# A change to a kernel

A Trainium2 kernel in raw Bass. Each change is traced through the code before it is run; then its result is given, and at the end why.

## The inputs

From the reference program:

~~~python
D_MODEL = 1024
BATCH = 1
SEQ = 256
DEPTH = 2
D_MIX = D_MODEL
HEAD_DIM = 64
RET_HEADS = 4
RET_WIDTH = RET_HEADS * HEAD_DIM
RET_CHUNK = 128
ROPE_BASE = 10000.0
NSA_HEADS = 8
NSA_KV_HEADS = 2
NSA_GROUP = NSA_HEADS // NSA_KV_HEADS
NSA_WIDTH = NSA_HEADS * HEAD_DIM
NSA_KV_WIDTH = NSA_KV_HEADS * HEAD_DIM
CMP_LEN = 32
CMP_STRIDE = 16
SEL_LEN = 64
N_SELECT = 16
WINDOW = 512
NSA_QBLOCK = 64
N_BRANCH = 3
FORCE_SCORE = 1.0e4
LRU_WIDTH = D_MIX - RET_WIDTH - NSA_WIDTH
LRU_BLOCKS = 4
LRU_BLOCK_DIM = LRU_WIDTH // LRU_BLOCKS
CONV_WIDTH = 4
LRU_C = 8.0
DEEPNORM_ALPHA = (2.0 * DEPTH) ** 0.25
DEEPNORM_BETA = (8.0 * DEPTH) ** -0.25
LN_EPS = 1e-5
IN_SIZES = (RET_WIDTH,) * 4 + (NSA_WIDTH,) + (NSA_KV_WIDTH,) * 6 + (NSA_WIDTH, NSA_HEADS * N_BRANCH, LRU_WIDTH, LRU_WIDTH)
D_IN = sum(IN_SIZES)
IN_SPLIT_POINTS = tuple(int(v) for v in np.cumsum(IN_SIZES)[:-1])
N_MIXERS = 2
DSW_GROUPS = ((128, 1), (512, 4), (2048, 16))
DSW_N_GROUPS = len(DSW_GROUPS)
def setup_inputs(seed=0):
    out = dict(first_inputs(seed))
    for name, value in second_inputs(seed + 1).items():
        if name != "x":
            out[name + "_2"] = value
    return out
def setup_inputs(seed=0):
    import zlib
    import numpy as np
    out = dict(_drawn_inputs(seed))
    spreads = {}
    factors = {'nsa_cmp_pos': 4.6,
     'lru_conv_b': 4.727,
     'lru_b_a': 8.0,
     'lru_b_x': 8.0,
     'norm_mix_2': 6.167,
     'norm_ffn_2': 3.516,
     'a_q_gain_2': 8.0,
     'a_k_gain_2': 8.0,
     'b_q_gain_2': 8.0,
     'b_k_gain_2': 8.0}
    for name, (base, spread) in spreads.items():
        noise = np.random.default_rng([zlib.crc32(name.encode()), seed]).standard_normal(out[name].shape)
        drawn = base * np.exp(spread * noise) if base else spread * noise
        out[name] = __import__('jax').numpy.asarray(drawn.astype(out[name].dtype))
    for name, factor in factors.items():
        out[name] = (out[name] * factor).astype(out[name].dtype)
    return out
~~~

## The kernel

This version passes the check below. Parts that the changes do not touch are left out, as marked.

~~~python
import math
from contextlib import ExitStack
import numpy as np
import concourse.bass as bass
from concourse import mybir
S = 256
TT = S // 128
D = 1024
KD = D // 128
HD = 64
LAYERS = 2
D_IN = 3352
D_FF = 4096
RET_HEADS, NSA_HEADS, NSA_GROUPS, DSW_GROUPS, DSW_HEADS, MOBA_HEADS = 4, 8, 2, 3, 8, 16
N_CMP = 15
# ... lines 16 to 24 left out
def shape_constants():
# ... lines 26 to 36 left out
    seen = (np.arange(16)[None, :] * 16 + 31 <= tok[:, None]) & (np.arange(16)[None, :] < N_CMP)
# ... lines 38 to 81 left out
def build(nc, dram, out):
# ... lines 83 to 141 left out
        before = sum(d["last"] for d in BLOCKS[:b])
# ... lines 143 to 152 left out
    STG0 = [0, 8, None, 16]
# ... lines 154 to 168 left out
    with ctx:
        def sb(name, shape, dt=F):
            return ctx.enter_context(nc.sbuf_tensor(name, shape, dt))
        def sem(name):
            return ctx.enter_context(nc.semaphore(name))
# ... lines 174 to 229 left out
        def cut(at, n, pattern=None, **sizes):
# ... lines 231 to 233 left out
        R = TT * PW
# ... lines 235 to 241 left out
        nT = cut(R, 3072, "p (c n) -> p c n", c=12)
        R += 3072
        blk = cut(R, 1024, "p (v m n) -> p v m n", v=2, m=16)
# ... lines 245 to 253 left out
        BLK, CW, LRU_T = R - 4864, R - 3840, R - 1792
# ... lines 255 to 263 left out
        cmp_pos = cut(LRU_T, 32, "p (v m) -> p v m", v=2)
# ... lines 265 to 319 left out
        pos_in = sem("pos_in")
        decay_in = sem("decay_in")
        ln_in = sem("ln_in")
        y_ready = sem("y_ready")
        ln_norm = sem("ln_norm")
        ln_fs_done = sem("ln_fs_done")
        scaled_done = sem("scaled_done")
        at_ps = sem("at_ps")
        at_hi = sem("at_hi")
        at_lo = sem("at_lo")
        vec_sb = sem("vec_sb")
        vec_out = sem("vec_out")
        bias_in = [sem(f"bias_in{i}") for i in range(4)]
        shared_bank = sem("shared_bank")
        fold_ps = sem("fold_ps")
        fold_a = sem("fold_a")
        fold_d = sem("fold_d")
        stg_ps = sem("stg_ps")
        stg_a = sem("stg_a")
        stg_d = sem("stg_d")
        rot_done = sem("rot_done")
        rs_ps = sem("rs_ps")
        rs_sb = sem("rs_sb")
        ro_ps = sem("ro_ps")
        ro_feat = sem("ro_feat")
        ro_feat_sb = sem("ro_feat_sb")
        rv_centred = sem("rv_centred")
# ... lines 347 to 352 stand in the diff
        cmp_kv_used = sem("cmp_kv_used")
        gate_factors = sem("gate_factors")
        cmp_s = sem("cmp_s")
        cmp_rows = sem("cmp_rows")
        cmp_rows_sb = sem("cmp_rows_sb")
        cmp_l = sem("cmp_l")
        cmp_p = sem("cmp_p")
        cmp_t = sem("cmp_t")
        cmp_pt = sem("cmp_pt")
        cmp_weighted = sem("cmp_weighted")
        s_ready = sem("s_ready")
        ttr_done = sem("ttr_done")
        p_ready = sem("p_ready")
        p_scaled = sem("p_scaled")
        pair_ps = sem("pair_ps")
        pair_hi = sem("pair_hi")
        pair_lo = sem("pair_lo")
        t_ready = sem("t_ready")
        pt_a = sem("pt_a")
        pt_d = sem("pt_d")
        o_ready = sem("o_ready")
        held_done = sem("held_done")
        lru_x = sem("lru_x")
        lru_xc = sem("lru_xc")
        lru_z = sem("lru_z")
        ret_done = sem("ret_done")
        lru_th = sem("lru_th")
# ... lines 380 to 382 left out
        lru_v2 = sem("lru_v2")
        lru_m = sem("lru_m")
        lru_y = sem("lru_y")
        h_done = sem("h_done")
        low_out = sem("low_out")
        hh_done = sem("hh_done")
        hl_done = sem("hl_done")
        qk_norm = sem("qk_norm")
        ssq_done = sem("ssq_done")
        rstd_done = sem("rstd_done")
        x_new = sem("x_new")
        out_done = sem("out_done")
        lam_abs = sem("lam_abs")
        lam_e = sem("lam_e")
        dve_step = sem("dve_step")
        small_in = sem("small_in")
        lru_in = sem("lru_in")
        gate_in = sem("gate_in")
        FOLD_BANK = [ps_mid[:, 512 * i:512 * i + 512] for i in range(5)] + [ps7]
        def bias_of(u):
            if u >= DSW_HEADS:
                return bias_T[:, S * (u % 4):S * (u % 4) + S]
            return bias_T[:, 768 * (u % 4):768 * (u % 4) + 768] if u % 4 < 2 else y[:, u % 4 - 2, 0:768]
        def folded(q, i, at):
            c0 = 1536 * (1 - q) + 256 * i + (0, 128, 1024)[at]
            step = (512, 512, 128)[at]
            return [c0 + step * j for j in range(2)], spread_columns(c0, step)
# ... lines 410 to 415 stand in the diff
            if u % 4 < 2:
                return turned_view(NSA_P + 384 * (u % 4) + at, 128)
            return y_turn[:, u % 4 - 2, 256 + at:384 + at]
        def dil_weights_turn(u, at):
            s = u % 6
            return turned_view(DIL_P + 1152 * s + at, 128) if s < 4 else tables_turn[:, 1152 * (s - 4) + at:1152 * (s - 4) + at + 128]
        def nsa_turned(u):
            return nsa_PT[u % 4 if u < 14 else u - 10]
        def nsa_scores(u):
            at = ((ps5, ps7) if u // 2 == 1 else (ps23[:, 0:512], ps23[:, 512:1024]))[u % 2]
            return at[:, 0:S], at[:, S:384]
        def nsa_gate(i):
            return proj[:, i, COL["ng"]:COL["ng"] + 512]
        def dil_weights(u):
            s = u % 6
            return dil_P[:, s, :] if s < 4 else tables[:, 1152 * (s - 4):1152 * (s - 4) + 1152]
        def dil_scores(e):
            return ps_mid[:, 1280 * e:1280 * e + 768], ps_mid[:, 1280 * e + 768:1280 * e + 1152]
        NEEDS = {"in0": X0, "out0": Y0, "in1": X1, "out1": Y1, "dsw": DSW_U, "dswo": DSW_Y,
                 "up0": FFN0_U, "moba": MOBA_U, "mobao": MOBA_Y, "up1": FFN1_U}
        def bank_of(a, i):
            return act_bank[i]
        def qk_block(b):
            if BLOCKS[b]["name"] == "dsw":
                i = b - FIRST["dsw"]
                return i, sq[i]
            i = (0, 1, None, 2, 3, None)[b - FIRST["moba"]]
# ... lines 443 to 464 left out
        def tiles(b, half):
            leads = b in (FIRST["out0"], FIRST["out1"]) and half == 0
            return Y_ORDER if leads else list(range(BLOCKS[b]["kts"]))
        def stage_count(ph, p, i):
            n = len(stage_plan(ph, p))
            return STG0[ph] + n * p + n
# ... lines 471 to 500 left out
        def _(sp):
            def x_pair(i):
                sp.dma_start(first_acts(i), dram["x_features"][:, 2 * i:2 * i + 2, :].rearrange("p k n -> p (k n)")).then_inc(x_in[i], 16)
            x_pair(0)
            for c, (b, j) in enumerate(CHUNKS):
                d = BLOCKS[b]
                r0 = d["row0"] + 512 * j
                if c < HEAD:
                    for k in range(4):
                        sp.dma_start(w_raw[:, c, k, :], d["w"][r0 + 128 * k:r0 + 128 * k + 128, d["c0"]:d["c0"] + 512]).then_inc(first_in[4 * c + k], 16)
                        if k % 2 and 4 * c + k < KD - 1:
                            x_pair(2 * c + k // 2 + 1)
                    continue
                if c >= RAW:
                    sp.wait_ge(w_lo_done, split_count(c - RAW))
                for c0, at, n in pieces(b):
                    src = d["w"][r0:r0 + 512, c0:c0 + n].rearrange("(k p) n -> p k n", p=128)
                    sp.dma_start(w_raw[:, c % RAW, :, at:at + n], src).then_inc(w_arrived[c % RAW], 16)
            rows = out[0].rearrange("(t p) d -> p t d", p=128)
            for half in range(2):
                sp.wait_ge(acc_free[half], free_count(NB) - 1)
            sp.dma_start(rows[:, :, 0:512], x[:, :, 0:512]).then_inc(out_done, 16)
            for half in range(2):
                sp.wait_ge(acc_free[half], free_count(NB))
                sp.dma_start(rows[:, half, 512:1024], x[:, half, 512:1024]).then_inc(out_done, 16)
            sp.wait_ge(out_done, 16 * 3)
        @block.gpsimd
        def _(pool):
# ... lines 529 to 534 stand in the diff
                    pool.wait_ge(lru_y, l)
                    pool.wait_ge(ret_done, l)
                    compression_weights(l)
                    pool.wait_ge(x_new, TT * l)
                pool.dma_start(cmp_pos[:, :, :], dram["nsa_cmp_pos"][l]).then_inc(pos_in, 16)
                if l == 0:
                    pool.wait_ge(vec_sb, 1)
                    pool.dma_start(bias_vec[0:24], vec[0:24, 0, :]).then_inc(vec_out, 16)
                    pool.dma_start(bias_vec[24:40], vec[0:16, 1, :]).then_inc(vec_out, 16)
                if l == 0:
                    b = FIRST[f"in{l}"] + 1
                    for half in range(2):
                        pool.wait_ge(acc_free[half], free_count(b) + 1)
                    compression_weights(l)
                    for e in range(2):
# ... lines 550 to 555 stand in the diff
            with nc.allow_non_contiguous_dma(reason="vectors of one element per partition"):
                pool.dma_start(bias_rows[0:24], dram["bias_rows"]).then_inc(rows_in, 16)
                pool.dma_start(allowed[0:24], dram["c_allowed"]).then_inc(allowed_in, 16)
                pool.wait_ge(w_hi_done, split_count(HEAD))
                pool.dma_start(ident[:, :], dram["c_ident"]).then_inc(ident_in, 16)
                pool.dma_start(lru_v[:, :, :, :], dram["lru_vectors"]).then_inc(lru_in, 16)
                pool.dma_start(conv_w[:, :, :, :], dram["lru_conv_w"]).then_inc(lru_in, 16)
                for dst, src in ((rope, "c_rope"), (causal, "c_causal"), (cmp_mask, "c_cmp_mask"), (cmp_any, "c_cmp_any"),
                                 (head_of, "c_head_of"), (half_of, "c_half_of"), (rep, "c_rep"), (eyes, "c_eyes")):
                    n = len(dst.shape)
                    pool.dma_start(dst[tuple([slice(None)] * n)], dram[src]).then_inc(consts_in, 16)
                compression_operands(0)
                pool.dma_start(qk_g[:, :], dram["qk_gains"]).then_inc(small_in, 16)
                pool.dma_start(norm_g[:, :, :], dram["norm_gains"]).then_inc(small_in, 16)
                for half in range(2):
                    pool.wait_ge(acc_free[half], free_count(FIRST["in0"] + 4))
                pool.dma_start(decay[:, :, :], dram["c_decay"]).then_inc(decay_in, 16)
                for l in range(LAYERS):
                    if l:
                        compression_operands(l)
                    pool.wait_ge(ret_done, l + 1)
                    if l == 0:
                        for t in range(TT):
                            pool.dma_start(x[:, t, :], dram["x"][0, 128 * t:128 * t + 128, :]).then_inc(x_rows, 16)
                    pool.wait_ge(lru_y, l + 1)
                    for i, nm in enumerate(("ln_g", "ln_b")):
                        pool.dma_start(ln_v[i], dram[nm][l].partition_broadcast(128)).then_inc(ln_in, 16)
                    pool.dma_start(ln_f[:, :, :], dram["ln_features"][l]).then_inc(ln_in, 16)
                for u in range(DSW_HEADS + MOBA_HEADS):
# ... lines 585 to 595 left out
                    if u < DSW_HEADS:
                        src = bass.AP(bias_vec.tensor, u * 384, [[1, 128], [8 * 384, 3], [1, S]])
                        dst = bias_of(u).rearrange("p (g n) -> p g n", g=3)
                    else:
                        src = bass.AP(bias_vec.tensor, (24 + u - DSW_HEADS) * 384, [[1, 128], [1, S]])
# ... lines 601 to 604 left out
        def _(pe):
# ... lines 606 to 665 left out
            def feature_steps(b, j):
# ... lines 667 to 672 left out
                for f in range(4):
# ... lines 674 to 676 left out
                    cols = slice(128 * f, 128 * f + 128)
# ... lines 678 to 692 left out
            def hidden_steps(b, j):
                c = CHUNK0[b] + j
                begins = b in (FIRST["up0"], FIRST["up1"])
                for f in range(4):
# ... lines 697 to 701 left out
                    cols = slice(128 * f, 128 * f + 128)
# ... lines 703 to 805 left out
            def retention_scores(l, heads):
                pe.wait_ge(stg_a, STG0[l] // 2 + 4)
                pe.wait_ge(stg_d, STG0[l] // 2 + 4)
# ... lines 809 to 834 left out
            def nsa_pair_scores(l, p):
                c, br = p // 2, p % 2
                if p == 0:
                    pe.wait_ge(stg_a, STG0[l] // 2 + 3)
                    pe.wait_ge(stg_d, STG0[l] // 2 + 2)
                elif p > 1:
                    pe.wait_ge(ttr_done, UNIT0[l] + (2 if p == 2 else 2 * p))
                if p == 1:
                    pe.wait_ge(stg_d, STG0[l] // 2 + 3)
                q = [nT[64 * e:64 * e + 64, c, :] for e in range(2)]
                k = [nT[64 * e:64 * e + 64, 8 + br, :] for e in range(2)]
# ... lines 846 to 887 left out
            def staged(ph, p):
                s = STG0[ph] + len(stage_plan(ph, p)) * (p + 1)
                pe.wait_ge(stg_a, s // 2)
                pe.wait_ge(stg_d, s // 2)
# ... lines 892 to 904 left out
            def dil_pair_scores(p):
# ... lines 906 to 912 left out
                for g in range(3):
                    for e in range(2):
                        o = dil_scores(e)[0][:, S * g:S * g + S]
                        mm = pe.matmul(o.rearrange("p (t n) -> p t n", t=2), q(e, g, 1), k(e, g, slice(0, 2)), start=True, stop=True)
# ... lines 917 to 1093 left out
                        block_scores(BLOCK_SCORES[u])
                for _ in rest:
                    pass
                for half in range(2):
                    tokens(o, half, (6,))
                tokens(o + 1, 0, (4, 5))
                for half in range(2):
                    tokens(o, half, (7,))
                tokens(o + 1, 0, (6, 7))
                tokens(o + 1, 1, (4,))
                residual_acts("mobao", 0)
                tokens(o + 1, 1, (5, 6, 7))
            def nsa_transposes(l, chunks, before):
                for half in range(2):
                    pe.wait_ge(acc_free[half], free_count(FIRST[f"in{l}"] + before))
                if l == 0:
                    pe.wait_ge(vec_sb, 1)
                for c in chunks:
                    for q in range(4 if c < 4 else 2):
                        i, t = q // 2, q % 2
                        if c >= 4:
                            src = proj_turn(t, COL[("nks", "nkw")[c - 4]])
                        elif c < 2:
                            src = proj_turn(t, COL["nq"] + 128 * (2 * c + i))
                        else:
                            src = turned_view(TWICE + 512 * t + 256 * (c - 2) + 128 * i, 128)
                        mm = turn(nsa_bank[c], 128 * q, src)
# ... lines 1121 to 1127 stand in the diff
                for m in range(16):
                    for v in range(2):
                        g = 32 * (2 * v + m % 2)
                        mm = pe.matmul(ps7[g:g + 32, 64 * v:64 * v + 64], blk[:, v, m, :], cw[:, v, m, :], start=m < 2, stop=m >= 14)
                mm.then_inc(cmp_raw, 1)
            def compressed_operands(l):
                pe.wait_ge(cmp_tok, l + 1)
                pe.matmul(ps7[:, 0:32], k_c2[0:64].rearrange("p c n -> p (c n)"), eyes[:, :], start=True, stop=True)
                pe.matmul(ps7[:, 64:128], rep[:, :], v_c[0:64], start=True, stop=True).then_inc(cmp_kv, 1)
            def compressed_scores(l):
                pe.wait_ge(cmp_kv_used, l + 1)
                for p in range(4):
                    mm = pe.matmul(ps7[32 * p:32 * p + 32, 256:512], k_bd.rearrange("p e n -> p (e n)"), nT[:, p, :], start=True, stop=True)
                mm.then_inc(cmp_rows, 1)
            def compressed_scores_turned(l):
                pe.wait_ge(cmp_rows_sb, l + 1)
                for t in range(TT):
                    mm = turn(ps7, 128 * t, turned_view(BLK + 768 + 128 * t, 128))
                mm.then_inc(cmp_s, 1)
            def compressed_transposes(l):
                pe.wait_ge(cmp_weighted, l + 1)
                for t in range(TT):
                    mm = turn(ps7, 128 * t, turned_view(BLK + 768 + 128 * t, 128))
                mm.then_inc(cmp_t, 1)
            def compressed_output(l, i):
                pe.wait_ge(cmp_pt, l + 1)
                for c in (2 * i, 2 * i + 1):
# ... lines 1155 to 1167 left out
            def hybrid(l):
# ... lines 1169 to 1193 left out
                between = {6: lambda: compressed_transposes(l), 11: lambda: retention_output(l)}
# ... lines 1195 to 1197 left out
                for u in range(16):
# ... lines 1199 to 1203 left out
                    if u in between:
                        between[u]()
# ... lines 1206 to 1237 left out
        def _(act):
# ... lines 1239 to 1253 left out
            def take(b, half):
# ... lines 1255 to 1262 left out
                if d["use"] == "proj" and d["c0"] == COL["nkc"] and d["name"].startswith("in"):
                    sums_of = ps[at][:, 0:256]
                    act.activation(twice[:, half, :].rearrange("p (h e n) -> p h e n", h=4, e=2),
                                   bass.AP(sums_of.tensor, sums_of.offset, [sums_of.ap[0], [64, 4], [0, 2], [1, 64]]), ACT.Copy)
# ... lines 1267 to 1346 left out
            def acts_hi(a, kts, gain=None, chunks=None, free=True):
                if a and free:
                    act.wait_ge(acc_ready, 2 * last_block[USED_BY[a - 1]] + 2)
                for i in range(kts // 2) if chunks is None else chunks:
                    act.wait_ge(at_ps, TRANS0[a] + i + 1)
                    to = operands(a, i)[0]
                    for k in range(2):
                        ins = act.activation(to[:, k, :], act_bank[i][:, S * k:S * k + S], ACT.Copy,
                                             scale=norm_g[:, gain, 2 * i + k:2 * i + k + 1])
                    ins.then_inc(at_hi, 1)
# ... lines 1357 to 1362 left out
            def normalized_scaled(l, t):
# ... lines 1364 to 1368 left out
                for i in (2 * t, 2 * t + 1):
# ... lines 1370 to 1372 left out
                    for k in range(4):
                        kt = 4 * (i % 2) + k
                        ins = act.activation(y[:, i % 2, 128 * k:128 * k + 128], act_bank[i][:, 128 * k:128 * k + 128],
                                             ACT.Identity, bias=gs[:, 1, kt:kt + 1], scale=gs[:, 0, kt:kt + 1])
                    ins.then_inc(scaled_done, 1)
# ... lines 1378 to 1380 left out
            def units(ph, n, hooks={}, start=None, front={}):
                weights = nsa_weights if ph < 2 else lambda u: block_P[:, u % 4, :]
                PT = nsa_turned if ph < 2 else lambda u: big_PT[:, u % 4, :]
                def staged(p):
                    plan = stage_plan(ph, p)
                    for i, (bank, gs, c) in enumerate(plan):
                        if c == 0:
                            act.wait_ge(stg_ps, stage_count(ph, p, i))
                            g = gs[0]
                            act.activation(stage[:, p % 2, 2 * g:2 * g + 2 * len(gs):2, :],
                                           bank[:, 0:S * len(gs)].rearrange("p (g n) -> p g n", n=S), ACT.Copy,
                                           scale=qk_gain[:, 1:2]).then_inc(stg_a, 1)
# ... lines 1393 to 1412 left out
                if start == "both":
# ... lines 1414 to 1508 left out
            def block_attention():
                f = FIRST["moba"]
                after_half(f + 2, 0)
                units(3, MOBA_HEADS, start="stage")
                take(f + 2, 1)
                units(3, MOBA_HEADS, start="first")
                units(3, MOBA_HEADS, start="second")
                units(3, MOBA_HEADS, start="second pair")
                splits(f + 2, 1)
                take(f + 3, 0)
                def hook7():
                    take(f + 5, 0)
                    splits(f + 4, 1)
                units(3, MOBA_HEADS, {0: lambda: splits(f + 3, 0), 1: lambda: splits(f + 3, 1), 2: lambda: splits(f + 4, 0), 3: lambda: (take(f + 4, 0), take(f + 4, 1)), 5: lambda: splits(f + 4, 1), 6: lambda: splits(f + 5, 0), 9: lambda: splits(f + 5, 1),
                                       12: lambda: splits(f + 6, 0)},
                      front={1: lambda: take(f + 3, 1), 8: lambda: (take(f + 5, 0), take(f + 5, 1))})
                pair_high(7)
            def nsa_transposed(l, c):
                act.wait_ge(stg_ps, STG0[l] + c + 1)
                at, k = ((0, 2), None, (4, 2), None, (8, 1))[c]
                act.activation(nT[:, at:at + k, :].rearrange("p c n -> p (c n)"), nsa_bank[c][:, 0:S * k], ACT.Copy,
                               scale=HD ** -0.5 if c == 0 else 1.0).then_inc(stg_a, 1)
            def lru_exponentials():
                act.wait_ge(lam_abs, 1)
                act.activation(lam_exp[:, :], lam_exp[:, :], ACT.Exp, scale=-1.0).then_inc(lam_e, 1)
            def hybrid(l):
                gemms(f"in{l}", 2)
                b = FIRST[f"in{l}"] + 2
                act.wait_ge(vec_out, 32)
                nsa_transposed(l, 0)
                if l == 0:
                    splits(b - 1, 1)
                take(b, 0)
                take(b, 1)
# ... lines 1543 to 1550 stand in the diff
                        act.wait_ge(acc_free[half], free_count(b + 4))
                    act.activation(y[:, :, 0:256], proj[:, :, COL["rg"]:COL["rg"] + 256], ACT.Tanh, scale=0.5).then_inc(tanh_done, 1)
                def hook1():
                    take(b + 1, 0)
                    take(b + 1, 1)
                def hook5():
                    take(b + 2, 0)
                    take(b + 2, 1)
                def front6():
                    act.wait_ge(cmp_t, l + 1)
                    act.activation(cmp_PT, ps7[:, 0:256], ACT.Copy).then_inc(cmp_pt, 1)
                def hook6():
                    splits(b + 2, 1)
                def front4():
                    act.wait_ge(cmp_l, l + 1)
                    act.activation(cmp_L, cmp_L, ACT.Exp).then_inc(cmp_p, 1)
                def hook7():
                    lru_gates(l)
                def front8():
                    act.wait_ge(o_ready, 2 * l + 1)
                    act.activation(held, ps6[:, :], ACT.Copy).then_inc(held_done, 1)
                def hook8():
                    take(b + 3, 0)
                    act.wait_ge(stg_ps, STG0[l] + 7)
                    act.activation(ret_T[:, 0:2, :].rearrange("p c n -> p (c n)"), ps7[:, :], ACT.Copy).then_inc(stg_a, 1)
                    splits(b + 3, 0)
                def hook9():
                    lru_decay(l)
# ... lines 1579 to 1592 left out
                units(l, 16, {0: lambda: splits(b + 1, 0), 1: hook1, 2: lambda: splits(b + 1, 1), 3: lambda: splits(b + 2, 0), 5: hook5,
# ... lines 1594 to 1630 left out
            def square_sums(i):
# ... lines 1632 to 1634 left out
                for t in range(TT):
                    if i == 0:
                        act.wait_ge(x_new, TT * (LAYERS - 1) + t + 1)
                    ins = act.activation(y[:, t, :], x[:, t, :], ACT.Square, accum_out=rms_sum[:, t:t + 1])
                ins.then_inc(ssq_done, 1)
# ... lines 1640 to 1649 left out
                split_hi(c)
            for l in range(LAYERS):
                hybrid(l)
                for t in range(TT):
                    splits(FIRST[f"out{l}"] + t, 0)
                    splits(FIRST[f"out{l}"] + t, 1)
                    if t:
                        take(FIRST[("in1", "dsw")[l]], 0)
                    normalized_scaled(l, t)
            gemms("dsw", 6, begin=lambda: square_sums(0))
            dilated()
            gemms("dswo", also={(1, 0): lambda: acts_hi(FFN0_U, KD, 2, (0, 1), False)})
            gemms("up0", also={(0, 0): lambda: residual_rest(FFN0_U, 2, 1)})
            gemms("down0", also={(7, 0): lambda: acts_hi(MOBA_U, KD, 1, (0, 1), False)})
            gemms("moba", 2, also={(0, 0): lambda: residual_rest(MOBA_U, 1, 2)})
            block_attention()
            o = FIRST["mobao"]
            splits(o, 1)
            acts_hi(FFN1_U, KD, 3, (0, 1), False)
            splits(o + 1, 0)
            splits(o + 1, 1)
            gemms("up1", also={(0, 0): lambda: residual_rest(FFN1_U, 3, 3)})
            gemms("down1")
        @block.vector
        def _(dve):
            steps = [0]
            def done(ins):
# ... lines 1677 to 1684 stand in the diff
                dve.wait_ge(w_hi_done, split_count(c))
                hi = w_hi[:, c % RING, :, 0:n]
                lo = w_lo[:, c % RING, :, 0:n]
                dve.tensor_tensor(lo, w_raw[:, c % RAW, :, 0:n], hi.bitcast(F), ALU.subtract).then_inc(w_lo_done, 1)
            def rsqrt(v, scale, eps, o):
                n = v.shape[-1]
                at = st if n <= 16 else block_st
                m, a, c = at[:, 2, 0:n], at[:, 3, 0:n], at[:, 4, 0:n]
                s = 0.75 ** 0.5
                done(dve.tensor_scalar(m, v, scale, eps, ALU.mult, ALU.add))
                done(dve.tensor_scalar(o.bitcast(I32), m.bitcast(I32), -0.5, float(0x5EB759DF), ALU.mult, ALU.add))
                done(dve.tensor_tensor(a, o, o, ALU.mult))
                done(dve.scalar_tensor_tensor(out=c, in0=a, scalar=4.0 * s, in1=m, op0=ALU.mult, op1=ALU.mult))
                done(dve.scalar_tensor_tensor(out=a, in0=c, scalar=-10.0 / 3.0 * s, in1=c, op0=ALU.add, op1=ALU.mult))
                done(dve.scalar_tensor_tensor(out=o, in0=a, scalar=3.75, in1=o, op0=ALU.add, op1=ALU.mult))
                done(dve.tensor_tensor(a, o, o, ALU.mult))
                done(dve.scalar_tensor_tensor(out=c, in0=a, scalar=-0.5, in1=m, op0=ALU.mult, op1=ALU.mult))
                done(dve.scalar_tensor_tensor(out=o, in0=c, scalar=1.5, in1=o, op0=ALU.add, op1=ALU.mult))
            def rsqrt_column(v, eps, o):
                m, a, c = st[:, 2, 0:1], st[:, 3, 0:1], st[:, 4, 0:1]
                sg, k = 0.5948897004127502, 1.5894495248794556
                done(dve.tensor_scalar(m, v, sg, sg * eps, ALU.mult, ALU.add))
                done(dve.tensor_scalar(o.bitcast(I32), m.bitcast(I32), -0.5, float(1594320208 - 2 ** 31), ALU.mult, ALU.add))
                done(dve.tensor_scalar(c, o, o, m, ALU.mult, ALU.mult))
                done(dve.scalar_tensor_tensor(out=a, in0=c, scalar=-10.0 / 3.0 * sg, in1=c, op0=ALU.add, op1=ALU.mult))
                done(dve.scalar_tensor_tensor(out=o, in0=a, scalar=5.0 * sg * sg, in1=o, op0=ALU.add, op1=ALU.mult))
                done(dve.tensor_scalar(c, o, o, m, ALU.mult, ALU.mult))
                done(dve.scalar_tensor_tensor(out=o, in0=c, scalar=-k, in1=o, op0=ALU.add, op1=ALU.mult))
            def take(b, half):
# ... lines 1714 to 1742 left out
                elif d["use"] == "qk" and half == 1:
# ... lines 1744 to 1746 left out
                    heads = [spread(rstd[:, i, 0:1], [(1, 2), (0, 8)]) for i in range(2)]
# ... lines 1748 to 1751 left out
                    dve.tensor_tensor(v, v, spread(st[:, 6, 0:1], [(8, 2), (1, 8), (0, HD)]), ALU.mult).then_inc(qk_norm, 1)
                if d["use"] == "relu2":
# ... lines 1754 to 1757 left out
                    both = t.rearrange("p (f n) -> p f n", f=2)
                    dve.tensor_tensor(both, up_bank[half][:, :, 0:S], both, ALU.add).then_inc(acc_free[at], 1)
# ... lines 1760 to 1762 left out
            def block_roots():
                heads = [spread(rstd[:, i, 0:1], [(0, 2), (1, 2), (0, 8)]) for i in range(2)]
# ... lines 1765 to 1768 left out
            def block_norms(b, h0=0, n=8):
                for i in range(2):
                    at = BLOCKS[b - 1 + i]["c0"] + HD * h0
                    v = qkv[:, :, at:at + HD * n].rearrange("p t (h d) -> p t h d", d=HD)
                    dve.tensor_tensor(v, v, spread(block_st[:, 6, 16 * i + h0:16 * i + h0 + 1], [(8, 2), (1, n), (0, HD)]), ALU.mult).then_inc(qk_norm, 1)
# ... lines 1774 to 1873 left out
            def acts_lo(a, kts, gain=None, chunks=None):
                for i in range(kts // 2) if chunks is None else chunks:
                    dve.wait_ge(at_hi, ACT0[a] + LRU_CHUNK[a] + i + 1)
                    hi, lo = operands(a, i)
                    for k in range(2):
                        ins = dve.scalar_tensor_tensor(
# ... lines 1880 to 1882 left out
                    ins.then_inc(at_lo, 1)
# ... lines 1884 to 1891 left out
            def rotate():
                half = HD // 2
                def part(v, c0, e):
                    base = v[:, :, c0 + half * e:c0 + half * e + 1]
                    return spread(base, [(v.ap[1][0], 2), (HD, 8), (1, half)])
                for e in range(2):
                    cos, sin = [spread(rope[:, i, 0, 0:1], [(half, 2), (0, 8), (1, half)]) for i in range(2)]
                    dve.tensor_tensor(part(rot, 0, e), part(proj, COL["rq"], e), cos, ALU.mult)
                    done(dve.tensor_tensor(part(rot_b, 0, e), part(proj, COL["rq"], 1 - e), sin, ALU.mult))
                for e in range(2):
                    ins = dve.tensor_tensor(part(rot, 0, e), part(rot, 0, e), part(rot_b, 0, e), (ALU.subtract, ALU.add)[e])
                ins.then_inc(rot_done, 1)
            def units(ph, n, hooks={}, start=None):
                weights = nsa_weights if ph < 2 else lambda u: block_P[:, u % 4, :]
                PT = big_PT
                def staged(p):
                    plan = stage_plan(ph, p)
                    for i, (bank, gs, c) in enumerate(plan):
                        if c == 1:
                            dve.wait_ge(stg_ps, stage_count(ph, p, i))
                            if ph == 3:
                                dve.wait_ge(stg_a, STG0[ph] // 2 + p + 1)
                            g = gs[0]
                            dve.tensor_copy(stage[:, p % 2, 2 * g + 1:2 * g + 2 * len(gs):2, :],
                                            bank[:, 0:S * len(gs)].rearrange("p (g n) -> p g n", n=S)).then_inc(stg_d, 1)
                def logits(u):
# ... lines 1918 to 1923 left out
                    else:
                        bu = u + DSW_HEADS
                        dve.wait_ge(bias_in[bu % 4], 16 * (bu // 4 + 1))
                        m1, m0 = spread(bias_of(bu)[:, 255:256], [(-1, S)]), spread(bias_of(bu)[:, 127:128], [(-1, 128)])
# ... lines 1928 to 1939 left out
                def gated_pair(u):
# ... lines 1941 to 1944 left out
                    for e in range(2):
                        p, h = weights(u + e), 2 * (u // 4) + e
                        at = 3 * h + 1 + u // 2 % 2
                        for t, a, o in ((1, 0, S), (0, S, 384)):
                            ins = dve.tensor_scalar(p[:, a:o], p[:, a:o], r[:, e, t:t + 1], gate_c[:, t, at:at + 1], ALU.mult, ALU.mult)
                        ins.then_inc(p_scaled, 1)
# ... lines 1951 to 1961 left out
                if start == "both":
# ... lines 1963 to 2009 left out
            def dilated():
# ... lines 2011 to 2015 left out
                def logits(u):
# ... lines 2017 to 2021 left out
                    for i, n, at, o in ((0, S, 0, 768), (1, 128, 768, 1152)):
                        dve_in = dil_scores(u % 2)[i].rearrange("p (g n) -> p g n", g=3)
                        ins = dve.tensor_tensor_reduce(out=dil_weights(u)[:, at:o].rearrange("p (g n) -> p g n", g=3), in0=dve_in,
                                                       in1=spread(bias_of(u)[:, n - 1:n], [(S, 3), (-1, n)]), scale=-1.0, scalar=3.0e38,
                                                       op0=ALU.add, op1=ALU.min, accum_out=ttr[:, u % 4, 1 - i:2 - i])
                    ins.then_inc(ttr_done, 1)
# ... lines 2028 to 2074 left out
            def block_attention():
                f = FIRST["moba"]
                units(3, MOBA_HEADS, start="stage")
                splits(f + 2, 0)
                units(3, MOBA_HEADS, start="both")
                units(3, MOBA_HEADS, start="next")
                units(3, MOBA_HEADS, start="scaled")
                units(3, MOBA_HEADS, start="second pair")
# ... lines 2083 to 2091 left out
                units(3, MOBA_HEADS, {1: hook1, 2: lambda: splits(f + 3, 1), 3: lambda: splits(f + 4, 0), 4: hook4, 5: hook5, 7: lambda: splits(f + 4, 1), 9: lambda: splits(f + 5, 0), 12: lambda: splits(f + 5, 1), 14: lambda: splits(f + 6, 0)})
# ... lines 2093 to 2101 left out
                dve.tensor_tensor(ret_P[:, h, 0:S], o[:, 0:S], decay[:, h, :], ALU.mult)
                dve.tensor_tensor(ret_P[:, h, S:384], o[:, S:384], decay[:, h, 0:128], ALU.mult).then_inc(rs_sb, 1)
            def gate_silu(l, c0, n, g0):
                g = proj[:, :, g0:g0 + n]
                return dve.scalar_tensor_tensor(out=g, in0=y[:, :, c0:c0 + n], scalar=1.0, in1=g, op0=ALU.add, op1=ALU.mult)
            ret_o = ps7.rearrange("p (h d) -> p h d", d=HD)
            cen = tmp_tok[:, 0:512].rearrange("p (h d) -> p h d", d=HD)
            squ = tmp_tok[:, 512:1024].rearrange("p (h d) -> p h d", d=HD)
            def centred_values(l):
                for half in range(2):
                    dve.wait_ge(acc_free[half], free_count(FIRST[f"in{l}"] + 6))
                rv = proj[:, :, COL["rv"]:COL["rv"] + 256].rearrange("p t (h d) -> p t h d", d=HD)
                done(dve.tensor_reduce(out=spread(st[:, 0, 0:1], [(4, 2), (1, 4)]), in_=rv, axis=AX, op=ALU.add))
                dve.scalar_tensor_tensor(out=rv, in0=spread(st[:, 0, 0:1], [(4, 2), (1, 4), (0, HD)]), scalar=-1.0 / HD,
                                         in1=rv, op0=ALU.mult, op1=ALU.add).then_inc(rv_centred, 1)
            def retention_norm(l):
                dve.wait_ge(ro_squares, l + 1)
                done(dve.tensor_reduce(out=st[:, 5, 0:8], in_=squ, axis=AX, op=ALU.add))
                rsqrt(st[:, 5, 0:8], 4.0 / HD, 4.0e-5, st[:, 6, 0:8])
            def retention_gated(l):
                dve.wait_ge(tanh_done, 3 * l + 1)
                done(gate_silu(l, 0, 256, COL["rg"]))
                done(dve.tensor_tensor(cen, ret_o, spread(st[:, 6, 0:1], [(1, 8), (0, HD)]), ALU.mult))
                dve.tensor_tensor(spread(y[:, 0, 0:1], [(HD, 4), (D, 2), (1, HD)]), cen.rearrange("p (t h) d -> p h t d", t=2),
                                  spread(proj[:, 0, COL["rg"]:COL["rg"] + 1], [(HD, 4), (PW, 2), (1, HD)]), ALU.mult).then_inc(ret_done, 1)
            def nsa_transposed(l, chunks):
                for c in chunks:
                    dve.wait_ge(stg_ps, STG0[l] + c + 1)
# ... lines 2130 to 2149 stand in the diff
                dve.tensor_copy(v_c[0:64], ps7[64:128, 64:128]).then_inc(cmp_tok, 1)
            def compressed_operands(l):
                dve.wait_ge(cmp_kv, l + 1)
                dve.tensor_tensor(k_bd, spread(ps7[:, 0:1], [(16, 2), (1, 16)]),
                                  spread(half_of[:, 0:1], [(1, 2), (0, 16)]), ALU.mult)
                dve.tensor_tensor(v_bd, spread(ps7[:, 64:65], [(0, 8), (1, HD)]),
                                  spread(head_of[:, 0:1], [(1, 8), (0, HD)]), ALU.mult).then_inc(cmp_kv_used, 1)
            def compressed_logits(l):
                dve.wait_ge(cmp_s, l + 1)
                lv = cmp_L.rearrange("p (t h n) -> p t h n", t=2, h=8)
                rows = cmp_L.rearrange("p (r n) -> p r n", n=16)
                done(dve.tensor_tensor(lv, ps7[:, 0:256].rearrange("p (t h n) -> p t h n", t=2, h=8),
                                       spread(cmp_mask[:, 0, 0:1], [(16, 2), (0, 8), (1, 16)]), ALU.add))
                done(dve.tensor_reduce(out=st[:, 0, 0:16], in_=rows, axis=AX, op=ALU.max))
                dve.tensor_tensor(rows, rows, spread(st[:, 0, 0:1], [(1, 16), (0, 16)]), ALU.subtract).then_inc(cmp_l, 1)
            def compressed_weights(l):
                rows = cmp_L.rearrange("p (r n) -> p r n", n=16)
                dve.wait_ge(cmp_p, l + 1)
                done(dve.tensor_reduce(out=st[:, 1, 0:16], in_=rows, axis=AX, op=ALU.add))
                done(dve.reciprocal(st[:, 2, 0:16], st[:, 1, 0:16]))
                co = cmp_w[:, 0:16].rearrange("p (t h) -> p t h", t=2)
                done(dve.tensor_tensor(co, st[:, 2, 0:16].rearrange("p (t h) -> p t h", t=2),
                                       spread(gate_c[:, 0, 0:1], [(24, 2), (3, 8)]), ALU.mult))
                done(dve.tensor_tensor(co, co, spread(cmp_any[:, 0:1], [(1, 2), (0, 8)]), ALU.mult))
                dve.tensor_tensor(rows, rows, spread(cmp_w[:, 0:1], [(1, 16), (0, 16)]), ALU.mult).then_inc(cmp_weighted, 1)
            def hybrid(l):
                gemms(f"in{l}", 2, begin=(lambda: scale_residual(0)) if l else None)
                b = FIRST[f"in{l}"] + 2
                dve.wait_ge(vec_out, 32)
                nsa_transposed(l, (1,))
                if l == 0:
                    splits(b - 1, 1)
                dve.wait_ge(consts_in, 16 * 8)
                nsa_transposed(l, (3,))
# ... lines 2184 to 2194 stand in the diff
                    splits(b + 1, 0)
                def hook2():
                    compressed_operands(l)
                    dve.wait_ge(cmp_rows, l + 1)
                    dve.tensor_copy(cmp_L, ps7[:, 256:512]).then_inc(cmp_rows_sb, 1)
                    splits(b + 1, 1)
                def hook3():
                    compressed_logits(l)
                    lru_conv(l, 0)
                def hook5():
                    splits(b + 2, 0)
                    lru_conv(l, 1)
                def hook6():
                    for half in range(2):
                        dve.wait_ge(acc_free[half], free_count(b + 3))
                    rotate()
                def hook8():
                    lru_gate(l)
                    dve.wait_ge(stg_ps, STG0[l] + 8)
                    dve.tensor_copy(ret_T[:, 2:4, :].rearrange("p c n -> p (c n)"), ps5[:, :]).then_inc(stg_d, 1)
                def hook9():
                    splits(b + 3, 0)
                    decay_scores(l, 0)
                    decay_scores(l, 1)
                def hook10():
                    decay_scores(l, 2)
                    decay_scores(l, 3)
# ... lines 2222 to 2232 left out
                units(l, 16, {1: hook1, 2: hook2, 3: hook3, 4: lambda: compressed_weights(l),
# ... lines 2234 to 2254 left out
            def lru_conv(l, c):
# ... lines 2256 to 2262 left out
                for s in (1, 2, 3):
                    ins = dve.scalar_tensor_tensor(out=xc[:, c, s:S], in0=xv[:, 0:S - s], scalar=w[:, 3 - s:4 - s],
                                                   in1=xc[:, c, s:S], op0=ALU.mult, op1=ALU.add)
                    if s < 3:
                        done(ins)
                ins.then_inc(lru_xc, 1)
            def lru_gate(l):
# ... lines 2270 to 2272 left out
                for c in range(2):
                    ins = dve.tensor_scalar(th_r[:, c, :], th_r[:, c, :], 1.0, lru_sp[:, 2 * l + c:2 * l + c + 1], ALU.add, ALU.mult)
                ins.then_inc(lru_nla, 1)
# ... lines 2276 to 2297 left out
            def layer_norm(l):
# ... lines 2299 to 2302 left out
                if l:
                    dve.tensor_tensor(ln_fs, ln_f, spread(norm_g[:, 0, 0:1], [(0, 2), (1, KD)]), ALU.mult).then_inc(ln_fs_done, 1)
# ... lines 2305 to 2370 left out
def kernel(**inputs):
# ... lines 2372 to 2375 left out
    for name, a in list(laid_out(inputs).items()) + list(shape_constants().items()):
# ... lines 2377 to 2383 left out
~~~

## The check

Each version is built for the chip and then run in the instruction-level simulator with its race detector on. The run must end, and the outputs must be finite and agree with the reference within bounds. A version can fail by a data race, a semaphore race, a deadlock, NaN or inf, wrong values, a read of memory that it has not written, or a refusal by the build. The simulator fills memory that was never written with NaN and refuses most reads of bytes that still belong to an earlier tile.

## Change 1, to the kernel above

~~~diff
--- before.py
+++ after.py
@@ -347,6 +347,7 @@
         ro_squares = sem("ro_squares")
         tanh_done = sem("tanh_done")
         cmp_blk = sem("cmp_blk")
+        blk_zero = sem("blk_zero")
         cmp_raw = sem("cmp_raw")
         cmp_tok = sem("cmp_tok")
         cmp_kv = sem("cmp_kv")
@@ -410,6 +411,8 @@
         def spread_columns(c0, step):
             v = qkv[:, 0:1, c0:c0 + 1]
             return bass.AP(v.tensor, v.offset, [v.ap[0], [step, 2], [4608, 2], [1, 128]])
+        def spread(ap, dims):
+            return bass.AP(ap.tensor, ap.offset, [ap.ap[0], *[list(d) for d in dims]])
         def nsa_weights(u):
             return nsa_P[:, u % 4, :] if u % 4 < 2 else y[:, u % 4 - 2, 256:640]
         def nsa_weights_turn(u, at):
@@ -529,6 +532,21 @@
             def compression_weights(l):
                 for v in range(2):
                     pool.dma_start(cw[:, v], dram["nsa_cmp_w"][l, v].rearrange("(m q) e -> q m e", q=128)).then_inc(cw_in, 16)
+            def compression_rows(l, v):
+                if v == 0:
+                    pool.memset(spread(blk[:, 0, 0, 15:16], [(512, 2), (32, 16), (16, 2)]), 0.0).then_inc(blk_zero, 1)
+                    pool.wait_ge(blk_zero, l + 1)
+                else:
+                    pool.wait_ge(cmp_blk, 4 * l + 2)
+                pool.wait_ge(stg_a, STG0[l] // 2 + 2)
+                pool.wait_ge(stg_d, STG0[l] // 2 + 2)
+                pool.wait_ge(pos_in, 16 * (l + 1))
+                for e in range(2):
+                    r = slice(64 * e, 64 * e + 64)
+                    pool.tensor_tensor(
+                        spread(blk[r, v, 0, 0:1], [(32, 16), (16, 2), (1, N_CMP)]),
+                        spread(nT[r, 4 + 2 * v, e:e + 1], [(2, 16), (S, 2), (16, N_CMP)]),
+                        spread(cmp_pos[r, v, 0:1], [(1, 16), (0, 2), (0, N_CMP)]), ALU.add).then_inc(cmp_blk, 1)
             def compression_operands(l):
                 if l:
                     pool.wait_ge(y_ready, 2 * l)
@@ -550,6 +568,8 @@
                         for m in range(LAYERS):
                             for i in range(2):
                                 pool.dma_start(gate_w[64 * e:64 * e + 64, m, i, :, 64 * e:64 * e + 64], dram["lru_gates"][e, :, m, i]).then_inc(gate_in, 16)
+                for v in range(2):
+                    compression_rows(l, v)
             pool.memset(gate_w[:, :, :, :, :], 0.0).then_inc(gatew_zero, 1)
             pool.wait_ge(gatew_zero, 1)
             pool.wait_ge(w_hi_done, 4)
@@ -1121,7 +1141,7 @@
                     mm.then_inc(stg_ps, 1)
             def compress(l):
                 pe.wait_ge(consts_in, 16 * 8)
-                pe.wait_ge(cmp_blk, 2 * l + 2)
+                pe.wait_ge(cmp_blk, 4 * l + 4)
                 pe.wait_ge(cw_in, 16 * 2 * (l + 1))
                 pe.wait_ge(stg_d, STG0[l] // 2 + 3)
                 pe.wait_ge(ttr_done, UNIT0[l] + 4)
@@ -1543,8 +1563,8 @@
                 nsa_transposed(l, 2)
                 nsa_transposed(l, 4)
                 splits(b, 0)
+                units(l, 16, start="both")
                 splits(b, 1)
-                units(l, 16, start="both")
                 units(l, 16, start="second pair")
                 def retention_gate():
                     for half in range(2):
@@ -1677,8 +1697,6 @@
                 steps[0] += 1
                 ins.then_inc(dve_step, 1)
                 dve.wait_ge(dve_step, steps[0])
-            def spread(ap, dims):
-                return bass.AP(ap.tensor, ap.offset, [ap.ap[0], *[list(d) for d in dims]])
             def split_lo(c):
                 b, j = CHUNKS[c]
                 n = BLOCKS[b]["n"]
@@ -2130,20 +2148,6 @@
                     at, k = (None, (2, 2), None, (6, 2), None, (9, 1))[c]
                     dve.tensor_scalar(nT[:, at:at + k, :].rearrange("p c n -> p (c n)"), nsa_bank[c][:, 0:S * k],
                                       HD ** -0.5 if c == 1 else 1.0, None, ALU.mult).then_inc(stg_d, 1)
-            def compression_rows(l, v, between=None):
-                dve.memset(spread(blk[:, v, 0, 15:16], [(32, 16), (16, 2), (1, 1)]), 0.0)
-                dve.wait_ge(stg_a, STG0[l] // 2 + 2)
-                dve.wait_ge(stg_d, STG0[l] // 2 + 2)
-                dve.wait_ge(pos_in, 16 * (l + 1))
-                for e in range(2):
-                    r = slice(64 * e, 64 * e + 64)
-                    ins = dve.tensor_tensor(
-                        spread(blk[r, v, 0, 0:1], [(32, 16), (16, 2), (1, N_CMP)]),
-                        spread(nT[r, 4 + 2 * v, e:e + 1], [(2, 16), (S, 2), (16, N_CMP)]),
-                        spread(cmp_pos[r, v, 0:1], [(1, 16), (0, 2), (0, N_CMP)]), ALU.add)
-                    if e == 0 and between:
-                        between()
-                ins.then_inc(cmp_blk, 1)
             def compressed_rows(l):
                 dve.wait_ge(cmp_raw, l + 1)
                 dve.tensor_copy(k_c2[0:64], spread(ps7[0:64, 0:1], [(0, 2), (1, HD)]))
@@ -2184,11 +2188,10 @@
                 for half in range(2):
                     dve.wait_ge(acc_free[half], free_count(b + 1))
                 done(dve.tensor_scalar(gate_c[:, :, :], gate_c[:, :, :], 1.0, 0.25, ALU.add, ALU.mult))
-                compression_rows(l, 0, between=lambda: nsa_transposed(l, (5,)))
+                nsa_transposed(l, (5,))
                 units(l, 16, start="both")
                 splits(b, 0)
                 units(l, 16, start="second pair")
-                compression_rows(l, 1)
                 splits(b, 1)
                 def hook1():
                     compressed_rows(l)
~~~

### Trace

1. The hunks, in order.
- H1 adds the semaphore `blk_zero`.
- H2 defines `spread` in the scope of `build`.
- H3 adds Pool's `compression_rows(l, v)`, touching `blk`, `nT`, `cmp_pos`, `blk_zero`, `cmp_blk`, `stg_a`, `stg_d` and `pos_in`.
- H4 calls it for v = 0, 1 at the end of `compression_operands`.
- H5 changes PE's wait on `cmp_blk` from `2 * l + 2` to `4 * l + 4`.
- H6 moves ACT's `units(l, 16, start="both")` ahead of `splits(b, 1)`.
- H7 deletes DVE's local `spread`.
- H8 deletes DVE's `compression_rows`.
- H9 leaves a bare `nsa_transposed(l, (5,))` and drops the second DVE call.

2. Names. DVE's remaining `spread` calls and Pool's new ones resolve to the definition in `build`, which has the same body. It is defined before the engine blocks. No printed line makes another one. Closed.

3. Shapes. `blk` is cut as 1024 elements with v=2, m=16, so n=32. The old memset used `[(32, 16), (16, 2), (1, 1)]` once per v. The new one uses `[(512, 2), (32, 16), (16, 2)]` from column 15: first column 15, then 31, 47, and last 15+512+480+16 = 1023. Those are the n=15 and n=31 columns of both v. The add writes `[(32, 16), (16, 2), (1, N_CMP)]`: columns 0..14 and 16..30 of each m. Together they cover all 1024 columns. Reads of `nT`: with e=1 the last column is 1+30+224 = 255, inside S=256, over chunks 4 and 5 for v=0 and 6 and 7 for v=1. Three free dimensions everywhere. Closed.

4. Is the operation legal on Pool? All operands are SBUF: `blk`, `nT` and `cmp_pos` are cuts of one on-chip region, not PSUM. The Trainium skill's GPSIMD page lists memset among that engine's operations and describes its elementwise `TENSOR_TENSOR` add; only PSUM is out of reach. Each half has input and output on the same partitions, 0..63 or 64..127, and partitions come from dim 0. The dtype of these cuts is not printed; the add is fp32-type arithmetic as it was on DVE. Nothing printed refuses it.

5. Who writes `nT` 4..7 before Pool reads? ACT's c=2 writes `(4, 2)`, its second `stg_a` increment after c=0. DVE's c=3 writes `(6, 2)`, its second `stg_d` increment after c=1. Pool waits for both at `STG0[l] // 2 + 2`: 2 and 2 for l=0. For l=1, STG0 is 8, giving 6 and 6. The layer-0 totals are four each: ACT c=0, 2, 4 and `ret_T[:, 0:2]`; DVE c=1, 3, 5 and `ret_T[:, 2:4]`. So 6 is reached exactly at c=2 and c=3 of layer 1. `cmp_pos` is covered by `pos_in` at 16 and 32. Closed.

6. Counts on `cmp_blk`. Layer 0: v=0 raises it to 2, Pool waits for `4 * l + 2` = 2, v=1 raises it to 4, PE waits for 4. Layer 1: 6, then 8, and PE waits for 8. All increments come from Pool in order, so each threshold has one meeting. The n=15 columns carry no `cmp_blk` increment; does PE see them? The memset raises `blk_zero` to l+1, Pool waits for that before any add, and PE waits for the adds. The chain is complete for both v.

7. Pool instructions on different cores: the GPSIMD page warns that consecutive instructions are not a barrier between Q7 cores. No Pool add reads bytes another Pool instruction wrote, and the writes are disjoint. The add's input comes from ACT, DVE and a DMA, all waited for. Closed.

8. Does Pool stall something that it must itself issue later? In layer 0, after `compression_rows` come `qk_g`, `norm_g`, `decay`, `x` and the layer-norm loads. The Pool waits need ACT through c=2 and DVE through c=3. ACT's printed path there is `gemms`, `vec_out` 32, c=0, splits, two takes, c=2; DVE's is `vec_out`, c=1, splits, `consts_in`, c=3. `vec_out` and the constants are issued earlier on Pool than the new adds. None of those printed waits names `small_in`, `decay_in` or `ln_in`. In layer 1, `compression_operands(1)` comes before the waits for `ret_done` 2 and `lru_y` 2, which need PE's compress to proceed, and that needs Pool's adds. No cycle appears.

9. H6: does ACT's `both` need work that depends on ACT's `splits(b, 1)`? DVE's order is c=5, `both`, `splits(b, 0)`, `second pair`, `splits(b, 1)`. `split_lo` waits `w_hi_done`; for `splits(b, 0)` ACT supplies this before `both`. A chunk of `splits(b, 1)` gets its low part only after DVE's `both` and `second pair` have run, so PE cannot have needed it before those scores in the old program either. The first scores need `stg_a` +3 (c=4, before `both` on ACT), `stg_d` +2, and +3 for p=1 (DVE's c=5, now issued before DVE's `both`). DVE's `both` therefore proceeds, ACT's `both` follows, then ACT's `splits(b, 1)`. The bodies of `start == "both"` are left out; the printed order shows no cycle.

10. Waits that went with H8. DVE no longer waits on `stg_a` +2, `stg_d` +2 or `pos_in`. Does a later DVE write rely on them? `compressed_rows` opens with `cmp_raw`, which PE raises after its `cmp_blk` wait, hence after Pool's reads of `nT` and `cmp_pos`. DVE's `lru_conv` calls come in hook3 and hook5, after hook1's `compressed_rows`, so a reuse of the space at `LRU_T` there is ordered. The `cmp_L` writes at `BLK + 768` come from hook2 on, after PE finished reading `blk`. Closed for the printed users.

11. Is the earlier memset safe? Formerly it ran on DVE after c=3; now it runs on Pool with only what precedes it in `compression_operands`. In layer 1 those include `pool.wait_ge(x_new, TT * l)` = 2, after layer 0's last use of `blk` and `cmp_L` (through `cmp_t`, `cmp_pt`, `o_ready` and the layer norm). In layer 0 they include `vec_sb`, and `acc_free` for both halves of in-block 1.

12. The open point is an alias: does another buffer, such as `twice` (2 × 512 columns, read by PE for c=2, 3), share `blk`'s bytes? The definition of `TWICE` and lines 245 to 253 and 255 to 263 are left out. Printed offsets place `BLK`, `CW` and `LRU_T` at consecutive ranges of 1024, 2048 and 1792, following `nT`, and show no such overlap. If there were one, the early memset could be a race. It stays a residual risk, not a finding.

13. Weighing. Reads, counts and legality hold on the printed lines. The riskiest new access is Pool's memset of `blk`, run ahead of the `stg` waits; `pool.wait_ge(x_new, TT * l)` closes it against layer 0's readers, and the `blk_zero` wait followed by `cmp_blk` closes it towards PE. A possible fault left is an unseen alias, which could be a data race. The forecast is a pass.

Verdict before the run: it passes the check (chance of passing: 73 in 100).

### Result

The version passed the check. It also gave the right result on a Trainium2 chip.

## Why change 1 passed

A near version failed with a data race:

~~~text
RaceCondition: Serialization hazard (Pool instruction with Q7 core 4 writing SBUF partitions 64-79 then Pool instruction with Q7 core 0 writing SBUF partitions 64-79): the earlier instruction is Pool instruction #32 and engine Pool is only synchronized with Pool instructions through #5 when the current instruction issues; two Q7 cores both reading, or both writing, the same 16 SBUF partitions at the same time can corrupt data and hang the Pool engine (seen on trn2 hardware). Make the Pool engine wait for the earlier instruction's completion before it issues the current one.
Earlier instruction:
[cut]
~~~

From that version to this one:

~~~diff
--- before.py
+++ after.py
@@ -348,4 +348,5 @@
         tanh_done = sem("tanh_done")
         cmp_blk = sem("cmp_blk")
+        blk_zero = sem("blk_zero")
         cmp_raw = sem("cmp_raw")
         cmp_tok = sem("cmp_tok")
@@ -533,5 +534,9 @@
                     pool.dma_start(cw[:, v], dram["nsa_cmp_w"][l, v].rearrange("(m q) e -> q m e", q=128)).then_inc(cw_in, 16)
             def compression_rows(l, v):
-                pool.memset(spread(blk[:, v, 0, 15:16], [(32, 16), (16, 2), (1, 1)]), 0.0)
+                if v == 0:
+                    pool.memset(spread(blk[:, 0, 0, 15:16], [(512, 2), (32, 16), (16, 2)]), 0.0).then_inc(blk_zero, 1)
+                    pool.wait_ge(blk_zero, l + 1)
+                else:
+                    pool.wait_ge(cmp_blk, 4 * l + 2)
                 pool.wait_ge(stg_a, STG0[l] // 2 + 2)
                 pool.wait_ge(stg_d, STG0[l] // 2 + 2)
@@ -539,9 +544,8 @@
                 for e in range(2):
                     r = slice(64 * e, 64 * e + 64)
-                    ins = pool.tensor_tensor(
+                    pool.tensor_tensor(
                         spread(blk[r, v, 0, 0:1], [(32, 16), (16, 2), (1, N_CMP)]),
                         spread(nT[r, 4 + 2 * v, e:e + 1], [(2, 16), (S, 2), (16, N_CMP)]),
-                        spread(cmp_pos[r, v, 0:1], [(1, 16), (0, 2), (0, N_CMP)]), ALU.add)
-                ins.then_inc(cmp_blk, 1)
+                        spread(cmp_pos[r, v, 0:1], [(1, 16), (0, 2), (0, N_CMP)]), ALU.add).then_inc(cmp_blk, 1)
             def compression_operands(l):
                 if l:
@@ -1138,5 +1142,5 @@
             def compress(l):
                 pe.wait_ge(consts_in, 16 * 8)
-                pe.wait_ge(cmp_blk, 2 * l + 2)
+                pe.wait_ge(cmp_blk, 4 * l + 4)
                 pe.wait_ge(cw_in, 16 * 2 * (l + 1))
                 pe.wait_ge(stg_d, STG0[l] // 2 + 3)
~~~

The easiest place to break is Pool's own order. The memset on `blk[:, 0, 0, 15:16]` starts at partition 0, so Q7 core 4 handles partitions 64-79. The `e == 1` add uses `r = slice(64, 128)`, and cores count from the operand's start, so core 0 handles 64-79. The bytes differ (columns 15 and 31 against 0-14 and 16-30), but the rule from the message is by 16-partition block: two cores must not both write, or both read, one at once, and Pool must wait for the earlier instruction's completion.

`pool.wait_ge(blk_zero, l + 1)`, fed by the memset's `.then_inc(blk_zero, 1)`, supplies that wait. The near version had a memset per `v` with no increment and no wait, and its message has core 4, then core 0, writing 64-79: likely the `v == 0` memset (#32) and the `e == 1` add. One memset for both `v` also removes a memset between the first and second pairs of adds. The adds alone do not conflict: `e == 0` and `e == 1` use cores 0-3 on different partitions, and `v == 1` repeats the same map. Layer 1's memset follows `x_new`, downstream of PE's `cmp_blk` wait.

The trace in hindsight. The forecast was right, but the deciding wait was credited with a different job. Step 7 is incomplete: "No Pool add reads bytes another Pool instruction wrote, and the writes are disjoint" holds for bytes only; the memset and the `e == 1` add share partitions 64-79 through cores 4 and 0. Step 13 then names the `blk_zero` wait as closing the memset "towards PE", when its first task is Pool against Pool. The numbers in steps 3, 5, 6 and 11 recount correctly. Step 9 rested on the left-out `start == "both"` bodies, and step 12 on the left-out `TWICE` and lines after `blk`; the pass on simulator and chip settles both for this version.

To carry over. When work moves to Pool, list the operand start partitions of each pair of Pool instructions, also of pairs with others in between, and map the Q7 cores from each start; where different cores both write, or both read, the same 16 partitions, look for a wait on the earlier one's completion even if the bytes are disjoint.
